# A change to a kernel

A Trainium2 kernel in Tile. Each change is traced through the code before it is run; then its result is given, and at the end why.

## The inputs

From the reference program:

~~~python
D_MODEL = 1024
BATCH = 1
SEQ = 512
DEPTH = 2
HEAD_DIM = 64
NSA_Q_HEADS = 8
NSA_KV_HEADS = 2
NSA_GROUP = NSA_Q_HEADS // NSA_KV_HEADS
CMP_LEN = 32
CMP_STRIDE = 16
CMP_HIDDEN = 128
SEL_LEN = 64
SEL_TOP_N = 16
WINDOW = 512
ATTN_Q_BLOCK = 128
SEL_Q_BLOCK = 32
N_BRANCHES = 3
GMLP_GROUPS = 8
GMLP_HEAD_DIM = 64
GMLP_CHUNK = 128
CONV_WIDTH = 3
FFN_HIDDEN = -(-8 * D_MODEL // (3 * 256)) * 256
Q_DIM = NSA_Q_HEADS * HEAD_DIM
KV_DIM = NSA_KV_HEADS * HEAD_DIM
GATE_DIM = NSA_Q_HEADS * N_BRANCHES
GMLP_DIM = GMLP_GROUPS * GMLP_HEAD_DIM
IN0_DIM = Q_DIM + 6 * KV_DIM + GATE_DIM + 2 * GMLP_DIM
MIX0_DIM = Q_DIM + GMLP_DIM
ALPHA = (2 * DEPTH) ** 0.25
BETA = (8 * DEPTH) ** -0.25
N_EVEN = (DEPTH + 1) // 2
N_ODD = DEPTH // 2
LN_EPS = 1e-5
NEG_INF = -1e30
FORCE_SCORE = 1e4
kernel_name = "hybrid_nsa_gmlp_shortconv_deepnorm_adaln"
_drawn_inputs = setup_inputs
def setup_inputs(seed: int = 0) -> dict:
    key = jax.random.key(seed)
    ks = jax.random.split(key, 24)
    f32 = jnp.float32
    nrm = lambda k, shape, s: jax.random.normal(k, shape, f32) * s
    D = D_MODEL
    return {
        "x": nrm(ks[0], (BATCH, SEQ, D), 1.0),
        "c": nrm(ks[1], (BATCH, D), 1.0),
        "ada_w": nrm(ks[2], (DEPTH, 2, D, 3 * D), 0.1 * D ** -0.5),
        "ada_b": nrm(ks[3], (DEPTH, 2, 3 * D), 0.01),
        "ln_g": 1.0 + nrm(ks[4], (DEPTH, 2, D), 0.01),
        "ln_b": nrm(ks[5], (DEPTH, 2, D), 0.01),
        "even_w_in": nrm(ks[6], (N_EVEN, D, IN0_DIM), D ** -0.5),
        "even_cmp_pos": nrm(ks[7], (N_EVEN, 2, CMP_LEN, HEAD_DIM), 0.02),
        "even_cmp_w1": nrm(ks[8], (N_EVEN, 2, CMP_LEN * HEAD_DIM, CMP_HIDDEN), (CMP_LEN * HEAD_DIM) ** -0.5),
        "even_cmp_w2": nrm(ks[9], (N_EVEN, 2, CMP_HIDDEN, HEAD_DIM), CMP_HIDDEN ** -0.5),
        "even_gmlp_norm_g": 1.0 + nrm(ks[10], (N_EVEN, GMLP_GROUPS, GMLP_HEAD_DIM), 0.01),
        "even_gmlp_ws": nrm(ks[11], (N_EVEN, GMLP_GROUPS, GMLP_CHUNK, GMLP_CHUNK), GMLP_CHUNK ** -0.5),
        "even_gmlp_bs": 1.0 + nrm(ks[12], (N_EVEN, GMLP_GROUPS, GMLP_CHUNK), 0.01),
        "even_w_out": nrm(ks[13], (N_EVEN, MIX0_DIM, D), BETA * MIX0_DIM ** -0.5),
        "odd_w_in": nrm(ks[14], (N_ODD, D, 3 * D), D ** -0.5),
        "odd_conv_w": nrm(ks[15], (N_ODD, CONV_WIDTH, D), CONV_WIDTH ** -0.5),
        "odd_w_out": nrm(ks[16], (N_ODD, D, D), BETA * D ** -0.5),
        "ffn_w_in": nrm(ks[17], (DEPTH, D, 2 * FFN_HIDDEN), D ** -0.5),
        "ffn_w_out": nrm(ks[18], (DEPTH, FFN_HIDDEN, D), BETA * FFN_HIDDEN ** -0.5),
    }
def setup_inputs(seed=0):
    import zlib
    import numpy as np
    out = dict(_drawn_inputs(seed))
    spreads = {}
    factors = {'ada_b': 4.407,
     'even_cmp_pos': 64.0,
     'even_gmlp_norm_g': 64.0,
     'even_gmlp_bs': 58.862,
     'even_cmp_w1': 2.741}
    for name, (base, spread) in spreads.items():
        noise = np.random.default_rng([zlib.crc32(name.encode()), seed]).standard_normal(out[name].shape)
        drawn = base * np.exp(spread * noise) if base else spread * noise
        out[name] = __import__('jax').numpy.asarray(drawn.astype(out[name].dtype))
    for name, factor in factors.items():
        out[name] = (out[name] * factor).astype(out[name].dtype)
    return out
~~~

## The kernel

This version passes the check below. Parts that the changes do not touch are left out, as marked.

~~~python
from contextlib import ExitStack
import concourse.bass as bass
import concourse.tile as tile
from concourse import mybir
from concourse._compat import with_exitstack
F32 = mybir.dt.float32
F32R = mybir.dt.float32r
I32 = mybir.dt.int32
AF = mybir.ActivationFunctionType
ALU = mybir.AluOpType
AX = mybir.AxisListType
PSUM = bass.MemoryType.PSUM
P = 128
D = 1024
S = 512
ST = S // P
KT = D // P
HID = 2816
ALPHA = 4.0 ** 0.25
EPS = 1e-5
BIG = 1e30
NB = 31
@with_exitstack
def trunk(ctx: ExitStack, tc: tile.TileContext, x, c, ada_w, ada_b, ln_g, ln_b, even_w_in,
# ... lines 25 to 30 left out
    const = ctx.enter_context(tc.tile_pool(name="const", bufs=1))
    wp = ctx.enter_context(tc.tile_pool(name="wp", bufs=3))
    rp = ctx.enter_context(tc.tile_pool(name="rp", bufs=2))
    hp = ctx.enter_context(tc.tile_pool(name="hp", bufs=2))
    vp = ctx.enter_context(tc.tile_pool(name="vp", bufs=2))
    ps = ctx.enter_context(tc.tile_pool(name="ps", bufs=2, space=PSUM))
    pm = ctx.enter_context(tc.tile_pool(name="pm", bufs=4, space=PSUM))
    po = ctx.enter_context(tc.tile_pool(name="po", bufs=1, space=PSUM))
    def out_tile(half):
        return po.tile([P, 512], F32, name="po", tag=("po", "pv")[half])
    ones = const.tile([P, P], F32, name="ones")
    ident = const.tile([P, P], F32, name="ident")
    flag = const.tile([P, 1], F32, name="flag")
# ... lines 44 to 49 left out
    st = sp.enter_context(tc.tile_pool(name="st", bufs=6))
    xr = const.tile([P, ST, D], F32, name="xr")
    cs = const.tile([P, KT], F32, name="cs")
    nc.scalar.dma_start(cs, c[0].rearrange("(p k) -> p k", k=KT))
    act(cs, cs, AF.Silu)
    prow = st.tile([19, D], F32, name="prow", bufs=1)
    pos = st.tile([32, 2, 2, 64], F32, name="pos", bufs=1)
    bsr = st.tile([8, P], F32, name="bsr", bufs=1)
    pc = const.tile([P, KT, 19], F32, name="pc")
    posT = const.tile([P, 2, 32], F32, name="posT")
    bsT = const.tile([P, 8], F32, name="bsT")
    def params_load():
        nc.scalar.dma_start(prow[0:4, :], ln_g.rearrange("l s d -> (l s) d"))
        nc.scalar.dma_start(prow[4:8, :], ln_b.rearrange("l s d -> (l s) d"))
        nc.scalar.dma_start(prow[8:11, :], odd_conv_w[0])
        for s in range(4):
            nc.scalar.dma_start(prow[11 + 2 * s:13 + 2 * s, :],
                                ada_b[s // 2, s % 2, 0:2 * D].rearrange("(w d) -> w d", w=2))
        for cc in range(2):
            nc.scalar.dma_start(pos[:, cc, 0, :], even_cmp_pos[0, cc])
            nc.scalar.dma_start(pos[:, cc, 1, :], even_cmp_pos[0, cc])
        nc.scalar.dma_start(bsr, even_gmlp_bs[0])
    def params():
        p = ps.tile([P, KT, 19], F32, name="pt", tag="tr")
        for k in range(KT):
            nc.tensor.transpose(p[:, k, :], prow[:, k * P:(k + 1) * P], ident[:19, :19])
        dve.tensor_copy(pc, p)
    def params2():
        p = ps.tile([P, 72], F32, name="pt", tag="tr")
        for cc in range(2):
            nc.tensor.transpose(p[:, cc * 32:(cc + 1) * 32],
                                pos[:, cc].rearrange("l a d -> l (a d)"), ident[:32, :32])
        nc.tensor.transpose(p[:, 64:72], bsr, ident[:8, :8])
        dve.tensor_copy(posT, p[:, 0:64].rearrange("p (a l) -> p a l", a=2))
        dve.tensor_copy(bsT, p[:, 64:72])
    gateb = [const.tile([P, D], F32, name="gateb"), None]
    mod = [const.tile([P, 2, KT], F32, name=f"mod{s}") for s in range(4)]
    g1 = [const.tile([P, KT], F32, name=f"g1_{s}") for s in range(4)]
    b1 = [const.tile([P, KT], F32, name=f"b1_{s}") for s in range(4)]
    def ada_src(s):
        l, w = divmod(s, 2)
        return ada_w[l, w].rearrange("(p k) n -> p k n", k=KT), ada_b[l, w:w + 1, :]
    def ada_add(acc, r, k):
        if k == 0:
            dve.tensor_scalar(acc, r, cs[:, 0:1], None, op0=ALU.mult)
        else:
            dve.scalar_tensor_tensor(acc, r, cs[:, k:k + 1], acc, op0=ALU.mult, op1=ALU.add)
    def ada_steps(s, chunks, in_psum=False):
        src, bias = ada_src(s)
        steps = [(j, i) for j in chunks for i in range(4)]
        accs, raws, rows = {}, {}, {}
        def load(n):
            if n < len(steps):
                j, i = steps[n]
                r = raws[n] = vp.tile([P, 2, 512], F32, name="ar", tag="ar", bufs=2)
                nc.scalar.dma_start(r, src[:, 2 * i:2 * i + 2, j * 512:(j + 1) * 512])
        def sbuf_acc():
            return vp.tile([P, 512], F32, name="acc", tag="acc", bufs=2)
        def settle(j):
            if in_psum:
                sb = sbuf_acc()
                act(sb, accs[j], AF.Copy)
                accs[j] = sb
        def finish(j):
            acc = accs.pop(j)
            p = ps.tile([P, 512], F32, name="pa", tag="tr")
            if j < 4:
                for q in range(4):
                    nc.tensor.transpose(p[:, q * P:(q + 1) * P], acc[:, q * P:(q + 1) * P], ident)
                dve.tensor_reduce(mod[s][:, j // 2, (j % 2) * 4:(j % 2) * 4 + 4],
                                  p.rearrange("p (q n) -> p q n", q=4), axis=AX.X, op=ALU.add)
            else:
                mm(p, ones, acc, start=True, stop=True)
                dve.scalar_tensor_tensor(gateb[s % 2][:, (j - 4) * 512:(j - 3) * 512], p, 1.0,
                                         rows.pop(j), op0=ALU.add, op1=ALU.add)
# ... lines 125 to 127 left out
        for n, (j, i) in enumerate(steps):
            load(n + 1)
            if i == 0:
                accs[j] = (po.tile([P, 512], F32, name="acc", tag=("po", "pv")[j % 2])
# ... lines 132 to 140 left out
            if i == 3:
                done = j
                if j >= 4:
                    rows[j] = vp.tile([P, 512], F32, name="gb", tag="gb", bufs=1)
# ... lines 145 to 150 left out
    def mod_finish(s):
        t = vp.tile([P, KT], F32, name="mt", tag="mt")
        b = 11 + 2 * s
        dve.scalar_tensor_tensor(t, mod[s][:, 1, :], 1.0, pc[:, :, b + 1], op0=ALU.add, op1=ALU.add)
        dve.scalar_tensor_tensor(g1[s], t, -1.0, pc[:, :, s - 1], op0=ALU.mult, op1=ALU.mult)
        dve.tensor_tensor(b1[s], t, pc[:, :, 4 + s - 1], op=ALU.mult)
        dve.tensor_tensor(b1[s], b1[s], mod[s][:, 0, :], op=ALU.add)
        dve.tensor_tensor(b1[s], b1[s], pc[:, :, b], op=ALU.add)
    bg = []
    fpool = []
    def background(n=1):
        for _ in range(n):
            while bg:
                try:
                    next(bg[0])
                    break
                except StopIteration:
                    bg.pop(0)
    def drain_background():
        while bg:
            background()
    class Stream:
        def __init__(self):
            self.units, self.loaded, self.ready = [], 0, 0
            self.raw, self.hl = {}, {}
            self.wx, self.n = None, 1
        def add(self, shape, src, fold=None):
            self.units.append((shape, src, fold))
            return len(self.units) - 1
        def load(self, n):
            while self.loaded < min(n, len(self.units)):
                shape, src, _ = self.units[self.loaded]
                r = rp.tile([P] + shape, F32, name="raw", tag="raw")
                src = src if isinstance(src, list) else [(None, src)]
                for d, a in src:
                    nc.sync.dma_start(r if d is None else d(r), a)
                self.raw[self.loaded] = r
                self.loaded += 1
        def pieces(self, lo_on=None, fold_on=None):
            u = self.ready
            self.load(u + 1)
            shape, _, fold = self.units[u]
            r = self.raw.pop(u)
            w = wp
            if self.wx is not None:
                w = wp if self.n % 4 else self.wx
                self.n += 1
            hi = w.tile([P] + shape, F32R, name="hi", tag="hi")
            lo = w.tile([P] + shape, F32R, name="lo", tag="lo")
            n0 = shape[0]
            parts = [slice(q, q + n0 // 2) for q in range(0, n0, n0 // 2)]
            self.hl[u] = (hi, lo)
            self.ready += 1
            if fold is not None:
                for sl in parts:
                    for k in range(sl.start, sl.stop):
                        (fold_on or dve).tensor_tensor(r[:, k, :], r[:, k, :], gateb[fold % 2], op=ALU.mult)
                yield
            for sl in parts:
                act(hi[:, sl], r[:, sl], AF.Copy)
            yield
            for sl in parts:
                (lo_on or dve).tensor_tensor(lo[:, sl], r[:, sl], hi[:, sl], op=ALU.subtract)
            self.load(self.ready + 2)
        def convert(self, n, lo_on=None, fold_on=None):
            while self.ready < min(n, len(self.units)):
                for _ in self.pieces(lo_on, fold_on):
                    pass
        def get(self, u, ahead=2):
            self.convert(u + 1)
            if self.ready < u + 1 + ahead:
                self.convert(self.ready + 1)
            return self.hl[u]
    ws = Stream()
    def cols(w, *at):
        v = w.rearrange("(k p) n -> p k n", p=P)
        if len(at) == 1:
            return ws.add([KT, 256], v[:, :, at[0]:at[0] + 256])
        return ws.add([KT, 256], [
            ((lambda r, i=i: r[:, :, i * P:(i + 1) * P]), v[:, :, a:a + P])
            for i, a in enumerate(at)])
    def rows(w, k, s):
        return ws.add([2, D], w[k * P:(k + 2) * P, :].rearrange("(k p) n -> p k n", p=P),
                      fold=s)
    def in_tile(p, u, q, h, sl=slice(0, S), ahead=2):
        hh, hl = h
        wh, wl = ws.get(u, ahead)
        n = 3 * KT
        i = 0
        for k in range(KT):
            a, b = wh[:, k, q * P:(q + 1) * P], wl[:, k, q * P:(q + 1) * P]
            for w, m in ((a, hh), (a, hl), (b, hh)):
                mm(p[:, sl], w, m[:, k, sl], start=i == 0, stop=i == n - 1)
                i += 1
    def out_mms(p, acts, us, t, half, ks, first, last):
        ah, al = acts
        i, n = 0, 3 * len(ks)
        for k in ks:
            wh, wl = ws.hl[us[k // 2]]
            c0 = slice(half * 512, half * 512 + 512)
            a, b = ah(k, t), al(k, t)
            for s_, w in ((a, wh), (a, wl), (b, wh)):
                mm(p, s_, w[:, k % 2, c0], start=first and i == 0, stop=last and i == n - 1)
                i += 1
    def out_evac(p, t, half):
        z = xr[:, t, half * 512:half * 512 + 512]
        dve.tensor_tensor(z, z, p, op=ALU.add)
    class Norm:
        def __init__(self, s):
            self.s = s
            self.h = None
            self.rowg = self.rowb = None
            self.lows = []
        def rows(self):
            s = self.s
            l, w = divmod(s, 2)
            self.rowg = fpool[0].tile([P, D], F32, name="rowg", tag="rowg", bufs=1)
            self.rowb = fpool[0].tile([P, D], F32, name="rowb", tag="rowb", bufs=1)
            pool.dma_start(self.rowg, ln_g[l, w:w + 1, :].to_broadcast([P, D]))
            pool.dma_start(self.rowb, ln_b[l, w:w + 1, :].to_broadcast([P, D]))
            a = 1.0 if s == 3 else ALPHA
            pool.tensor_scalar(self.rowg, self.rowg, -a, None, op0=ALU.mult)
            if s != 3:
                pool.tensor_scalar(self.rowb, self.rowb, a, None, op0=ALU.mult)
        def stats(self, t, half):
            if half == 0:
                self.st = vp.tile([P, 2, 6], F32, name="bst", tag="bst", bufs=2)
            dve.bn_stats(self.st[:, half, :], xr[:, t, half * 512:half * 512 + 512])
        def rstd(self, t):
            mv = vp.tile([P, 2], F32, name="mv", tag="mv", bufs=2)
            dve.bn_aggr(mv, self.st)
            v = vp.tile([P, 1], F32, name="v", tag="nv", bufs=2)
            hv = vp.tile([P, 1], F32, name="hv", tag="nh", bufs=2)
            y = vp.tile([P, 1], F32, name="y", tag="ny", bufs=2)
            q = vp.tile([P, 1], F32, name="q", tag="nq", bufs=2)
            newton(pool, mv[:, 1:2], v, hv, y, q)
            self.mu, self.y = mv, y
            return mv, y
        def norm(self, t, mv, y):
            z = xr[:, t, :]
            if self.s == 3:
                for half in range(2):
                    zh, c = z[:, half * 512:half * 512 + 512], slice(half * 512, half * 512 + 512)
                    dve.scalar_tensor_tensor(zh, zh, mv[:, 0:1], self.rowg[:, c],
                                             op0=ALU.subtract, op1=ALU.mult)
                for half in range(2):
                    zh, c = z[:, half * 512:half * 512 + 512], slice(half * 512, half * 512 + 512)
                    dve.scalar_tensor_tensor(zh, zh, y[:, 0:1], self.rowb[:, c],
                                             op0=ALU.mult, op1=ALU.add)
                    nc.sync.dma_start(out[0, t * P:(t + 1) * P, c], zh)
                return
            dve.tensor_scalar(z, z, mv[:, 0:1], y[:, 0:1], op0=ALU.subtract, op1=ALU.mult)
        def transpose(self, t):
            if self.h is None:
                self.h = new_h()
            post = [to_h(self.h, t, self.s + 1, b) for b in range(2)]
            self.lows += [f() for f in post]
        def low(self):
            for f in self.lows:
                f()
            self.lows = []
        def transpose_half(self, t, b):
            if self.h is None:
                self.h = new_h()
            return to_h(self.h, t, self.s + 1, b)
        def residual(self, t):
            z = xr[:, t, :]
            pool.tensor_tensor(z, z, self.rowg, op=ALU.mult)
            pool.tensor_tensor(z, z, self.rowb, op=ALU.add)
    def newton(e, var, v, hv, y, q):
        e.tensor_scalar(v, var, EPS, None, op0=ALU.add)
        e.tensor_scalar(hv, var, EPS, 0.5, op0=ALU.add, op1=ALU.mult)
        e.tensor_scalar(y.bitcast(I32), v.bitcast(I32), -0.5, float(0x5f3759df),
                        op0=ALU.mult, op1=ALU.add)
        for _ in range(3):
            e.tensor_scalar(q, y, y[:, 0:1], hv[:, 0:1], op0=ALU.mult, op1=ALU.mult)
            e.tensor_scalar(y, q, 1.5, y[:, 0:1], op0=ALU.subtract, op1=ALU.mult)
    def new_h():
        return (hp.tile([P, KT, S], F32R, name="hh", tag="h"),
                hp.tile([P, KT, S], F32R, name="hl", tag="h"))
    def to_h(h, t, s, b):
        sl = slice(t * P, (t + 1) * P)
        p = ps.tile([P, 4, P], F32, name="pt", tag="tr")
# ... lines 334 to 336 left out
        def post():
            v = vp.tile([P, 4, P], F32, name="v", tag="v", bufs=2)
            for q in range(4):
                k = b * 4 + q
                if b == 0 or s > 1:
                    act(v[:, q, :], p[:, q, :], AF.Identity, scale=g1[s][:, k:k + 1],
                        bias=b1[s][:, k:k + 1])
                else:
                    dve.tensor_scalar(v[:, q, :], p[:, q, :], g1[s][:, k:k + 1],
                                      b1[s][:, k:k + 1], op0=ALU.mult, op1=ALU.add)
            act(h[0][:, b * 4:b * 4 + 4, sl], v, AF.Copy)
            return lambda: dve.tensor_tensor(
                h[1][:, b * 4:b * 4 + 4, sl], v, h[0][:, b * 4:b * 4 + 4, sl], op=ALU.subtract)
# ... lines 350 to 376 left out
    for pr in range(4):
# ... lines 378 to 385 left out
    asrc, _ = ada_src(0)
    araw, aacc = {}, {}
    def quarter_load(q):
        for w in (0, 1):
            r = araw[q, w] = st.tile([P, KT, 256], F32, name="aw")
            a = w * D + q * 256
            nc.sync.dma_start(r, asrc[:, :, a:a + 256])
    def quarter(q):
        acc = vp.tile([P, 512], F32, name="acc", tag="acc", bufs=2)
# ... lines 395 to 400 left out
        p = ps.tile([P, 4, P], F32, name="pa", tag="tr")
        for w in range(4):
            nc.tensor.transpose(p[:, w, :], acc[:, w * P:(w + 1) * P], ident)
        two = slice(2 * q, 2 * q + 2)
        m4 = vp.tile([P, 2, 2], F32, name="m4", tag="mt")
# ... lines 406 to 409 left out
        for k in (2 * q, 2 * q + 1):
            p = ps.tile([P, S], F32, name="px", tag="tr")
            v = vp.tile([P, S], F32, name="v", tag="v", bufs=2)
# ... lines 413 to 417 left out
    first = [pm.tile([P, S], F32, name="pi", tag="mm") for _ in range(4)]
    first += [out_tile(0), out_tile(1)]
    def first_mms(u, ks):
        wh, wl = ws.hl[u]
        for m in (2 * u, 2 * u + 1):
            q = m % 2
            for k in ks:
                a, b = wh[:, k, q * P:(q + 1) * P], wl[:, k, q * P:(q + 1) * P]
                for z, (w, x_) in enumerate(((a, h[0]), (a, h[1]), (b, h[0]))):
                    mm(first[m], w, x_[:, k, :], start=k == 0 and z == 0,
                       stop=k == KT - 1 and z == 2)
# ... lines 429 to 453 left out
    ep = ev.enter_context(tc.tile_pool(name="ep", bufs=1))
    qp = [ep.tile([P, S], F32R, name=f"qp{i}") for i in range(8)]
    KW = 32 + 2 * S
    khi = [ep.tile([P, KW], F32R, name=f"khi{g}") for g in range(2)]
    klo = [ep.tile([P, KW], F32R, name=f"klo{g}") for g in range(2)]
    vpk = ep.tile([P, 2, ST, 2, P], F32R, name="vpk")
    vcp = ep.tile([P, 2, P], F32R, name="vcp")
    gates = ep.tile([P, ST, 24], F32, name="gates")
    ptc = [ep.tile([P, S], F32R, name=f"ptc{i}") for i in range(2)]
    gm = ExitStack()
    gp = gm.enter_context(tc.tile_pool(name="gp", bufs=1))
    G = gp.tile([P, 2, 16, 64], F32, name="G", tag="big")
    w2 = gp.tile([P, 2, 64], F32, name="w2")
    w2v = gp.tile([P, 64], F32, name="w2v")
    ng = gp.tile([P, 512], F32, name="ng")
    wsT = gp.tile([P, 8, P], F32, name="wsT")
    hid = gp.tile([P, 2, 32], F32, name="hid")
    pb1 = gp.tile([P, 2], F32, name="pb1")
    hidv = gp.tile([P, 2, 2, 32], F32, name="hidv")
# ... lines 473 to 478 left out
    def load_w1(cc):
        w1 = gp.tile([P, 16, P], F32, name="w1", tag="u")
        nc.sync.dma_start(w1, even_cmp_w1[0, cc].rearrange("(r p) n -> p r n", p=P))
        return w1
# ... lines 483 to 489 left out
    def compress_in(cc, p):
        for par in range(2):
            for g in range(2):
                src = p[g * 64:(g + 1) * 64, :].rearrange("p (n r two) -> p two r n", r=8, two=2)
                for hf in range(2):
                    o = G[par * 64:(par + 1) * 64, cc, hf * 8:hf * 8 + 8, g * NB:g * NB + NB]
                    act(o, src[:, par, :, hf:hf + NB], AF.Copy)
    def evac_k(br, p):
        off = 32 + br * S
        o = slice(off, off + S)
        ab = [(slice(g * 64, g * 64 + 64), slice(64 - g * 64, 128 - g * 64)) for g in range(2)]
        for g, (a, b) in enumerate(ab):
            for d in (a, b):
                act(khi[g][d, o], p[a, :], AF.Copy)
        for g, (a, b) in enumerate(ab):
            for d in (a, b):
                dve.tensor_tensor(klo[g][d, o], p[a, :], khi[g][a, o], op=ALU.subtract)
    def evac_q(mt, p):
        ab = [(slice(hf * 64, hf * 64 + 64), slice(64 - hf * 64, 128 - hf * 64))
              for hf in range(2)]
        for hf, (a, b) in enumerate(ab):
            act(qp[2 * mt + hf][a, :], p[a, :], AF.Copy, scale=-0.125)
        for hf, (a, b) in enumerate(ab):
            qt = qp[2 * mt + hf]
            dve.scalar_tensor_tensor(qt[b, :], p[a, :], -0.125, qt[a, :],
                                     op0=ALU.mult, op1=ALU.subtract)
# ... lines 516 to 523 left out
    def compress(cc, w1):
        p = ps.tile([P, 64], F32, name="pc1", tag="tr")
        for r in range(16):
            mm(p, w1[:, r, :], G[:, cc, r, :], start=r == 0, stop=r == 15)
        dve.tensor_copy(pb1[:, cc:cc + 1], p[:, 62:63])
        src = p[:, 0:62].rearrange("p (g n) -> p g n", g=2)
        if cc == 0:
            act(hid[:, :, :NB], src, AF.Gelu_apprx_tanh, bias=pb1[:, 0:1])
        else:
            for dup in range(2):
                act(hidv[:, :, dup, :NB], src, AF.Gelu_apprx_tanh, bias=pb1[:, 1:2])
    def compress_k():
        p = ps.tile([P, 2, 32], F32, name="pk", tag="tr")
        mm(p.rearrange("p g n -> p (g n)"), w2.rearrange("p a d -> p (a d)"),
           hid.rearrange("p g n -> p (g n)"), start=True, stop=True)
        for g in range(2):
            act(khi[g][:, 0:32], p[:, g, :], AF.Copy)
            dve.tensor_tensor(klo[g][:, 0:32], p[:, g, :], khi[g][:, 0:32], op=ALU.subtract)
    def compress_v():
        p = ps.tile([64, 2, 64], F32, name="pv", tag="tr")
        for g in range(2):
            mm(p[:, g, :], hidv[:, g].rearrange("p a n -> p (a n)"), w2v, start=True, stop=True)
        act(vcp[0:64, :, 0:64], p, AF.Copy)
        dve.tensor_tensor(vcp[0:64, :, 64:128], p, vcp[0:64, :, 0:64], op=ALU.subtract)
# ... lines 548 to 550 left out
    for q in range(2):
        p = pm.tile([P, S], F32, name="pi", tag="mm")
# ... lines 553 to 558 left out
    def s_major(units, n, evac, between=None):
        tiles = [pm.tile([P, n], F32, name="pi", tag="mm") for _ in range(ST)]
# ... lines 561 to 575 left out
    def evac_v(t, p):
        src = p.rearrange("p (b n) -> p b n", b=2)[:, :, 0:P].rearrange(
            "p b (g d) -> p b g d", g=2)
        act(vpk[:, :, t, :, 0:64], src, AF.Copy)
        dve.tensor_tensor(vpk[:, :, t, :, 64:128], src, vpk[:, :, t, :, 0:64], op=ALU.subtract)
        dve.tensor_copy(gates[:, t, :], p[:, 280:304])
    v = gp.tile([P, ST, 512], F32, name="vv", tag="big")
    nm8 = gp.tile([P, 8], F32, name="nm8")
    nt = [gp.tile([P, ST, 8], F32, name=f"nt{i}") for i in range(4)]
    def evac_w(t, p):
# ... lines 586 to 588 left out
        dve.tensor_reduce(nm8, v3, axis=AX.X, op=ALU.add)
        dve.tensor_scalar(nm8, nm8, 1.0 / 64, None, op0=ALU.mult)
        dve.tensor_tensor(v3, v3, nm8.unsqueeze(2).to_broadcast([P, 8, 64]), op=ALU.subtract)
        sq = vp.tile([P, 512], F32, name="sq", tag="v", bufs=2)
# ... lines 593 to 599 left out
    def var_w(t):
        dve.tensor_reduce(nt[0][:, t, :], sqs.pop(t).rearrange("p (g d) -> p g d", g=8),
                          axis=AX.X, op=ALU.add)
# ... lines 603 to 619 left out
    def after_first():
        compress(1, w1)
        compress_k()
        wsm = gp.tile([P, 8, P], F32, name="wsm", tag="u")
        pool.dma_start(wsm, even_gmlp_ws[0].rearrange("g t s -> t g s"))
        pool.affine_select(wsm, wsm, pattern=[[0, 8], [-1, P]], base=0,
                           channel_multiplier=1, compare_op=ALU.is_ge, fill=0.0)
        for t in range(ST):
            pool.tensor_scalar(xr[:, t, :], xr[:, t, :], ALPHA, None, op0=ALU.mult)
        return wsm
    box = []
    s_major(e_w, 512, evac_w, lambda: box.append(after_first()))
    def turn():
        compress_v()
        for b in range(2):
            p = ps.tile([P, 4, P], F32, name="pw", tag="tr")
            for q in range(4):
                nc.tensor.transpose(p[:, q, :], box[0][:, b * 4 + q, :], ident)
            act(wsT[:, b * 4:b * 4 + 4, :], p, AF.Copy)
        norm_w()
        box.append(gp.tile([P, ST, 512], F32, name="u", tag="u"))
# ... lines 641 to 643 left out
    for g in range(8):
        p = pm.tile([P, ST, 64], F32, name="pg", tag="mm")
# ... lines 646 to 650 left out
    gh = wp.tile([P, 4, S], F32R, name="gh", tag="hi")
    gl_ = wp.tile([P, 4, S], F32R, name="gl", tag="lo")
    for t in range(ST):
        p = ps.tile([P, 4, P], F32, name="pu", tag="tr")
# ... lines 655 to 660 left out
    ap = ev.enter_context(tc.tile_pool(name="ap", bufs=2))
    mstrip = ap.tile([P, S], F32, name="mstrip", bufs=1)
    cmask = ap.tile([P, ST, 32], F32, name="cmask", bufs=1)
# ... lines 664 to 671 left out
    act(gates, gates, AF.Tanh, scale=0.5)
    dve.tensor_scalar(gates, gates, 0.5, 0.5, op0=ALU.mult, op1=ALU.add)
    gc0 = gates[:, 0, :].rearrange("p (h b) -> p h b", b=3)[:, :, 0]
    dve.tensor_scalar(gc0, gc0, flag[:, 0:1], None, op0=ALU.mult)
    def qk(o, q, g, c0, c1):
        for z, kk in enumerate((khi[g], klo[g])):
            mm(o, q, kk[:, c0:c1], start=z == 0, stop=z == 1)
    class Item:
        def __init__(self, pe=None, post=None, bank=None):
            self.pe, self.post, self.bank = pe, post, bank
    def unit_a(i, g, un):
        L = (i + 1) * P
        ms = mstrip[:, S - L:S]
        def mask_max(o, src, msk, m):
            dve.tensor_tensor_reduce(out=o, in0=src, in1=msk, scale=1.0, scalar=3e38,
                                     op0=ALU.add, op1=ALU.min, accum_out=m)
        def init():
            if i == 0:
                un.sc = ap.tile([P, 4, 2, P], F32, name="sc0", tag="sc0")
            else:
                un.sc = hp.tile([P, 4, 2, L], F32, name="sc", tag="h")
            un.scc = ap.tile([P, 4, 32], F32, name="scc", tag="scc")
            un.nmx = ap.tile([P, 4, 3], F32, name="nmx", tag="nmx")
            un.ls = ap.tile([P, 4, 2], F32, name="ls", tag="ls")
            un.lc = ap.tile([P, 4], F32, name="lc", tag="lc")
            un.parts = {}
            if i == 3:
                un.pc = pm.tile([P, 4, 32], F32, name="pcm", tag="mm")
                for r in range(4):
                    qk(un.pc[:, r, :], qp[g * 4 + r][:, i * P:(i + 1) * P], g, 0, 32)
        def init_post():
            if i == 3:
                for r in range(4):
                    mask_max(un.scc[:, r, :], un.pc[:, r, :], cmask[:, i, :], un.nmx[:, r, 0:1])
        def head(r):
            q = qp[g * 4 + r][:, i * P:(i + 1) * P]
            pa = pm.tile([P, S], F32, name="pa", tag="mm")
            if i == 0:
                for z, kk in enumerate((khi[g], klo[g])):
                    mm(pa[:, 0:320].rearrange("p (b n) -> p b n", b=2), q,
                       kk[:, 0:1024].rearrange("p (b n) -> p b n", b=2)[:, :, 0:160],
                       start=z == 0, stop=z == 1)
                un.parts[r] = (pa[:, 0:32], pa[:, 32:160], pa[:, 192:320])
            else:
                pb = pm.tile([P, S], F32, name="pb", tag="mm")
                if i == 3:
                    qk(pa, q, g, 32, 32 + S)
                    un.parts[r] = (None, pa, pb)
                else:
                    qk(pa[:, 0:32 + L], q, g, 0, 32 + L)
                    un.parts[r] = (pa[:, 0:32], pa[:, 32:32 + L], pb[:, 0:L])
                qk(pb[:, 0:L], q, g, 32 + S, 32 + S + L)
        def head_post(r):
            parts = un.parts.pop(r)
            for b in (0, 1):
                mask_max(un.sc[:, r, b, :], parts[1 + b], ms, un.nmx[:, r, 1 + b:2 + b])
                o = un.sc[:, r, b, :]
                act(o, o, AF.Exp, scale=-1.0, bias=un.nmx[:, r, 1 + b:2 + b],
                    accum_out=un.ls[:, r, b:b + 1])
            if i != 3:
                mask_max(un.scc[:, r, :], parts[0], cmask[:, i, :], un.nmx[:, r, 0:1])
            if r == 3:
                dve.tensor_tensor(un.scc, un.scc, un.nmx[:, :, 0:1].to_broadcast([P, 4, 32]),
                                  op=ALU.subtract)
                act(un.scc, un.scc, AF.Exp, scale=-1.0)
            if r:
                weigh(r - 1)
        def weigh(r):
            l = un.ls[:, r, :]
            o = g * 12 + r * 3
            dve.reciprocal(l, l)
            dve.tensor_tensor(l, l, gates[:, i, o + 1:o + 3], op=ALU.mult)
            for b in (0, 1):
                o = un.sc[:, r, b, :]
                pool.tensor_scalar(o, o, un.ls[:, r, b:b + 1], None, op0=ALU.mult)
        def last():
            dve.tensor_reduce(un.lc, un.scc, axis=AX.X, op=ALU.add)
            weigh(3)
            dve.reciprocal(un.lc, un.lc)
            gv = gates[:, i, g * 12:(g + 1) * 12].rearrange("p (r b) -> p r b", b=3)[:, :, 0]
            dve.tensor_tensor(un.lc, un.lc, gv, op=ALU.mult)
            dve.tensor_tensor(un.scc, un.scc, un.lc.unsqueeze(2).to_broadcast([P, 4, 32]),
                              op=ALU.mult)
        return ([Item(init, init_post)]
                + [Item(lambda r=r: head(r), lambda r=r: head_post(r)) for r in range(4)]
                + [Item(None, last)])
    mixh, mixl = {}, {}
    def unit_b(i, g, un):
        kbs = [(b, kb) for kb in range(i + 1) for b in range(2)]
        n = len(kbs)
        banks, done = {}, []
        def turn_c():
            p = banks["c"] = ps.tile([32, S], F32, name="ptc", tag="tr")
            for r in range(4):
                nc.tensor.transpose(p[:, r * P:(r + 1) * P], un.scc[:, r, :], ident)
        def post_c():
            p, tcx = banks.pop("c"), ptc[g]
            act(tcx[0:32, :], p, AF.Copy)
            dve.tensor_tensor(tcx[32:64, :], p, tcx[0:32, :], op=ALU.subtract)
            done.append("c")
        def turn(x):
            b, kb = kbs[x]
            p = banks[x] = ps.tile([P, 4, P], F32, name="ptp", tag="tr")
            for r in range(4):
                nc.tensor.transpose(p[:, r, :], un.sc[:, r, b, kb * P:(kb + 1) * P], ident)
            values()
        def post(x):
            pf = banks.pop(x).rearrange("p r q -> p (r q)")
            th = ap.tile([P, S], F32R, name="th", tag="th")
            tl = ap.tile([P, S], F32R, name="tl", tag="tl")
            act(th, pf, AF.Copy)
            dve.tensor_tensor(tl, pf, th, op=ALU.subtract)
            done.append((x, th, tl))
        def values():
            for d in done:
                if d == "c":
                    un.o = po.tile([P, S], F32, name="pvo", tag="pv")
                    mm(un.o, vcp[:, g, :], ptc[g], start=True, stop=False)
                    continue
                x, th, tl = d
                b, kb = kbs[x]
                w = vpk[:, b, kb, g, :]
                mm(un.o, w, th, start=False, stop=False)
                mm(un.o, w, tl, start=False, stop=x == n - 1)
            done.clear()
        def fin():
            tmp = vp.tile([64, S], F32, name="tmp", tag="v", bufs=2)
            act(tmp, un.o[64:128, :], AF.Copy)
            mixf = vp.tile([P, 2, P], F32, name="mixf", tag="v", bufs=2)
            for hf in range(2):
                pv_ = un.o[0:64, :].rearrange("p (a b q) -> p b a q", b=2, q=P)[:, hf]
                tv_ = tmp.rearrange("p (a b q) -> p b a q", b=2, q=P)[:, hf]
                dve.tensor_tensor(mixf[hf * 64:hf * 64 + 64], pv_, tv_, op=ALU.add)
            if g == 0:
                mixh[i] = ap.tile([P, 4, P], F32R, name="mixh", tag="mixh", bufs=1)
                mixl[i] = ap.tile([P, 4, P], F32R, name="mixl", tag="mixl", bufs=1)
            two = slice(2 * g, 2 * g + 2)
            act(mixh[i][:, two, :], mixf, AF.Copy)
            dve.tensor_tensor(mixl[i][:, two, :], mixf, mixh[i][:, two, :], op=ALU.subtract)
        return ([Item(turn_c, post_c)]
                + [Item(lambda x=x: turn(x), lambda x=x: post(x)) for x in range(n)]
                + [Item(values), Item(values, fin)])
    norm = Norm(0)
    def piece(t, half, acts, us, then=None):
        box = []
        def pe():
            box.append(po.tile([P, 512], F32, name="po", tag="po"))
            out_mms(box[0], acts, us, t, half, range(4), True, True)
        def post():
            out_evac(box[0], t, half)
            if then:
                then()
        return Item(pe, post, "po")
    def gm_piece(t, half):
        return piece(t, half, (lambda k, t: gh[:, k, t * P:(t + 1) * P],
                               lambda k, t: gl_[:, k, t * P:(t + 1) * P]), e_o[0:2])
    def at_piece(t, half):
        def then():
            norm.stats(t, half)
            if half:
                norm.pend = norm.rstd(t)
        return piece(t, half, (lambda k, t: mixh[t][:, k, :], lambda k, t: mixl[t][:, k, :]),
                     e_o[2:4], then)
    def tr_items(t):
        items = []
        for b in range(2):
            box = []
            items.append(Item(lambda b=b, box=box: box.append(norm.transpose_half(t, b)),
                              lambda box=box: box[0]()()))
        return items
    def norm_item(t):
        return Item(None, lambda: norm.norm(t, *norm.pend))
    def conv_items():
        gen = ws.pieces(fold_on=pool)
        return [Item(None, lambda gen=gen: next(gen, None)) for _ in range(3)]
    def merge(*lists):
        items = []
        for n, l in enumerate(lists):
            items += [((x + 0.5) / len(l), n, f) for x, f in enumerate(l)]
        return [f for _, _, f in sorted(items, key=lambda z: z[:2])]
    def run(items):
        prev = None
        for it in items:
            if prev and prev.bank and prev.bank == it.bank:
                prev.post()
                prev = None
            if it.pe:
                it.pe()
            if prev and prev.post:
                prev.post()
            prev = it
        if prev and prev.post:
            prev.post()
    class Unit:
        pass
    order = [(i, g) for i in (3, 2, 1, 0) for g in (0, 1)]
    uns = [Unit() for _ in order]
    gms = [gm_piece(t, half) for t in range(ST) for half in range(2)]
    ats = lambda t: [at_piece(t, half) for half in range(2)]
    extra = {0: gms[:4], 1: gms[4:], 2: conv_items() + conv_items(),
             3: ats(3), 4: [norm_item(3)], 5: ats(2), 6: [norm_item(2)],
             7: ats(1) + tr_items(3), 8: [norm_item(1)] + tr_items(2)}
    ws.convert(e_o[1] + 1, fold_on=pool)
    items = []
    for k in range(9):
        a = unit_a(*order[k], uns[k]) if k < 8 else []
        b = unit_b(*order[k - 1], uns[k - 1]) if k else []
        items += a[:1] + merge(a[1:], b, extra[k])
    run(items)
    norm.first = slice(256, 512)
    norm.second = slice(0, 256)
    norm.hooks = {0: [lambda: run(ats(0))],
                  1: [lambda: norm.norm(0, *norm.pend), lambda: norm.transpose(1), norm.low],
                  3: [lambda: norm.transpose(0), norm.low]}
    def tail_norm(acts, us, norm):
        ws.get(us[-1], 0)
        pend, conv = None, ()
        for t in range(ST):
            pp = [out_tile(half) for half in range(2)]
            if t == 0:
                for half in range(2):
                    out_mms(pp[half], acts, us, t, half, range(3), True, False)
            for half in range(2):
                if t == 0:
                    out_mms(pp[half], acts, us, t, half, [3], False, True)
                else:
                    out_mms(pp[half], acts, us, t, half, range(4), True, True)
                out_evac(pp[half], t, half)
                norm.stats(t, half)
                if half == 0 and t:
                    norm.norm(t - 1, *pend)
                    norm.low()
            pend = norm.rstd(t)
            if t == 2 and ws.ready < min(us[-1] + 3, len(ws.units)):
                conv = ws.pieces()
                next(conv)
            if t == 3:
                list(conv)
            if t and norm.s != 3:
                norm.transpose(t - 1)
        norm.norm(3, *pend)
        norm.low()
    def start_in(units, norm):
        tiles = []
        for i, (u, q) in enumerate(units):
            p = pm.tile([P, S], F32, name="pi", tag="mm")
            in_tile(p, u, q, norm.h, norm.first, min(i, 1))
            tiles.append(p)
            for f in norm.hooks.get(i, ()):
                f()
            background()
        return tiles
    def tail_hooks(norm):
        norm.first, norm.second = slice(0, 256), slice(256, 512)
        norm.hooks = {1: [lambda: norm.transpose(3), norm.low]}
    ev.close()
    fp = ctx.enter_context(tc.tile_pool(name="fp", bufs=2))
    fpool.append(fp)
    gateb[1] = fp.tile([P, D], F32, name="gateb1", bufs=1)
    ws.wx = ctx.enter_context(tc.tile_pool(name="wx", bufs=1))
    def new_act():
        return (fp.tile([P, 4, S], F32R, name="ah", tag="ah"),
                fp.tile([P, 4, S], F32R, name="al", tag="al"))
    def acts_of(a):
        return (lambda k, t: a[0][:, k, t * P:(t + 1) * P],
                lambda k, t: a[1][:, k, t * P:(t + 1) * P])
    def split(f, a, k):
        act(a[0][:, k, :], f, AF.Copy)
        dve.tensor_tensor(a[1][:, k, :], f, a[0][:, k, :], op=ALU.subtract)
    def out_chunk(a, us, n):
        ws.get(us[-1], 0)
        for t in range(ST):
            if t % 2 == 0:
                ws.get(us[-1], 4 - len(us))
            for half in range(2):
                p = out_tile(half)
                out_mms(p, acts_of(a), us, t, half, range(n), True, True)
                out_evac(p, t, half)
            background()
    def run_ffn(s, prev, cfg):
        sizes, starts, ins, outs = cfg
        norm = Norm(s)
# ... lines 954 to 956 left out
        for ci in range(6):
            acts[ci] = new_act()
            for pr in range(sizes[ci] // 2):
# ... lines 960 to 970 left out
                for q in range(4):
# ... lines 972 to 979 left out
                    else:
                        p = pm.tile([P, S], F32, name="pi", tag="mm")
                        early = s == 1 and ci == 1 and pr == 0 and q < 2
                        in_tile(p, u, q % 2, prev.h, ahead=1 if early else 3)
                    if q < 2:
                        f = fp.tile([P, S], F32, name="sg", tag="sg", bufs=3)
# ... lines 986 to 1001 left out
    def run_odd(s, prev):
        norm = Norm(s)
        acts = {}
        bg.append(ada_steps(3, (4, 5)))
        for pr in range(4):
# ... lines 1007 to 1016 left out
            for q in range(6):
# ... lines 1018 to 1022 left out
                else:
                    p = pm.tile([P, S], F32, name="pi", tag="mm")
                    in_tile(p, u, q % 2, prev.h, ahead=3)
                if q < 2:
                    f = fp.tile([P, S + 2], F32, name="cz", tag="cz", bufs=2)
# ... lines 1028 to 1030 left out
                elif q < 4:
                    f = cz[q - 2]
                    dve.tensor_tensor(f[:, 2:], f[:, 2:], p, op=ALU.mult)
                    y = fp.tile([P, S], F32, name="y", tag="sg", bufs=3)
# ... lines 1035 to 1054 left out
_INS = ["x", "c", "ada_w", "ada_b", "ln_g", "ln_b", "even_w_in", "even_cmp_pos",
        "even_cmp_w1", "even_cmp_w2", "even_gmlp_norm_g", "even_gmlp_ws", "even_gmlp_bs",
        "even_w_out", "odd_w_in", "odd_conv_w", "odd_w_out", "ffn_w_in", "ffn_w_out"]
_OUTS = [((1, S, D), "float32")]
def kernel(**inputs):
# ... lines 1060 to 1066 left out
    for name in _INS:
        a = _np.ascontiguousarray(inputs[name])
        arrays[f"in_{name}_dram"] = a
        args.append(nc.dram_tensor(f"in_{name}_dram", a.shape, _mybir.dt.from_np(a.dtype),
                                   kind="ExternalInput").ap())
    for i, (shape, dtype) in enumerate(_OUTS):
        dt = _mybir.dt.from_np(_np.dtype(dtype))
        args.append(nc.dram_tensor(f"out_{i}_dram", shape, dt, kind="ExternalOutput").ap())
# ... lines 1075 to 1079 left out
~~~

## The check

Each version is built for the chip and then run in the instruction-level simulator with its race detector on. The run must end, and the outputs must be finite and agree with the reference within bounds. A version can fail by a data race, a semaphore race, a deadlock, NaN or inf, wrong values, a read of memory that it has not written, or a refusal by the build. The simulator fills memory that was never written with NaN and refuses most reads of bytes that still belong to an earlier tile. Tile gives a tile its slot at its first write; tiles of one tag take their slots in the order in which the code first writes them, while other ready work may be reordered; a deadlock over slots is found when the kernel is built. The race detector takes semaphore waits and drains, with what follows from them, as order. Queue order serves between TensorE's matmuls and transposes, except in the row-tile case below; on another engine it does not order a compute instruction's write after an earlier compute instruction's read, whatever the distance. It also counts as data races, when nothing orders them, two engines on one PSUM bank and 32-partition quadrant, reads included; two matmuls from different row tiles of one tiling mode into one bank and quadrant; and two Pool instructions in which different Q7 cores both read or both write the same 16 partitions, the cores being counted from each operand's start partition. A wait on an engine's compute instruction covers its earlier compute instructions. Most reads of SBUF or PSUM bytes last written under another tensor's name are refused, padding included.

## Change 1, to the kernel above

~~~diff
--- before.py
+++ after.py
@@ -173,7 +173,7 @@
         def __init__(self):
             self.units, self.loaded, self.ready = [], 0, 0
             self.raw, self.hl = {}, {}
-            self.wx, self.n = None, 1
+            self.wx, self.n = None, 0
         def add(self, shape, src, fold=None):
             self.units.append((shape, src, fold))
             return len(self.units) - 1
@@ -188,30 +188,30 @@
                 self.loaded += 1
         def pieces(self, lo_on=None, fold_on=None):
             u = self.ready
+            self.ready += 1
             self.load(u + 1)
             shape, _, fold = self.units[u]
             r = self.raw.pop(u)
-            w = wp
-            if self.wx is not None:
-                w = wp if self.n % 4 else self.wx
-                self.n += 1
-            hi = w.tile([P] + shape, F32R, name="hi", tag="hi")
-            lo = w.tile([P] + shape, F32R, name="lo", tag="lo")
             n0 = shape[0]
             parts = [slice(q, q + n0 // 2) for q in range(0, n0, n0 // 2)]
-            self.hl[u] = (hi, lo)
-            self.ready += 1
             if fold is not None:
                 for sl in parts:
                     for k in range(sl.start, sl.stop):
                         (fold_on or dve).tensor_tensor(r[:, k, :], r[:, k, :], gateb[fold % 2], op=ALU.mult)
                 yield
+            w = wp
+            if self.wx is not None:
+                w = self.wx if self.n % 4 == 1 else wp
+                self.n += 1
+            hi = w.tile([P] + shape, F32R, name="hi", tag="hi")
+            lo = w.tile([P] + shape, F32R, name="lo", tag="lo")
+            self.hl[u] = (hi, lo)
             for sl in parts:
                 act(hi[:, sl], r[:, sl], AF.Copy)
             yield
             for sl in parts:
                 (lo_on or dve).tensor_tensor(lo[:, sl], r[:, sl], hi[:, sl], op=ALU.subtract)
-            self.load(self.ready + 2)
+            self.load(u + 3)
         def convert(self, n, lo_on=None, fold_on=None):
             while self.ready < min(n, len(self.units)):
                 for _ in self.pieces(lo_on, fold_on):
@@ -692,8 +692,7 @@
                 un.sc = hp.tile([P, 4, 2, L], F32, name="sc", tag="h")
             un.scc = ap.tile([P, 4, 32], F32, name="scc", tag="scc")
             un.nmx = ap.tile([P, 4, 3], F32, name="nmx", tag="nmx")
-            un.ls = ap.tile([P, 4, 2], F32, name="ls", tag="ls")
-            un.lc = ap.tile([P, 4], F32, name="lc", tag="lc")
+            un.ls = ap.tile([P, 4, 3], F32, name="ls", tag="ls")
             un.parts = {}
             if i == 3:
                 un.pc = pm.tile([P, 4, 32], F32, name="pcm", tag="mm")
@@ -721,37 +720,34 @@
                     qk(pa[:, 0:32 + L], q, g, 0, 32 + L)
                     un.parts[r] = (pa[:, 0:32], pa[:, 32:32 + L], pb[:, 0:L])
                 qk(pb[:, 0:L], q, g, 32 + S, 32 + S + L)
+        def exp(o, r, b):
+            act(o, o, AF.Exp, scale=-1.0, bias=un.nmx[:, r, b:b + 1],
+                accum_out=un.ls[:, r, b:b + 1])
         def head_post(r):
             parts = un.parts.pop(r)
-            for b in (0, 1):
-                mask_max(un.sc[:, r, b, :], parts[1 + b], ms, un.nmx[:, r, 1 + b:2 + b])
-                o = un.sc[:, r, b, :]
-                act(o, o, AF.Exp, scale=-1.0, bias=un.nmx[:, r, 1 + b:2 + b],
-                    accum_out=un.ls[:, r, b:b + 1])
+            for b in (1, 2):
+                mask_max(un.sc[:, r, b - 1, :], parts[b], ms, un.nmx[:, r, b:b + 1])
+                exp(un.sc[:, r, b - 1, :], r, b)
             if i != 3:
                 mask_max(un.scc[:, r, :], parts[0], cmask[:, i, :], un.nmx[:, r, 0:1])
-            if r == 3:
-                dve.tensor_tensor(un.scc, un.scc, un.nmx[:, :, 0:1].to_broadcast([P, 4, 32]),
-                                  op=ALU.subtract)
-                act(un.scc, un.scc, AF.Exp, scale=-1.0)
-            if r:
-                weigh(r - 1)
-        def weigh(r):
-            l = un.ls[:, r, :]
-            o = g * 12 + r * 3
+            exp(un.scc[:, r, :], r, 0)
+            if r == 2:
+                weigh(0)
+        def weigh(z):
+            two = slice(2 * z, 2 * z + 2)
+            l = un.ls[:, two, :]
+            o = g * 12 + 6 * z
             dve.reciprocal(l, l)
-            dve.tensor_tensor(l, l, gates[:, i, o + 1:o + 3], op=ALU.mult)
-            for b in (0, 1):
-                o = un.sc[:, r, b, :]
-                pool.tensor_scalar(o, o, un.ls[:, r, b:b + 1], None, op0=ALU.mult)
+            dve.tensor_tensor(l, l, gates[:, i, o:o + 6].rearrange("p (r b) -> p r b", b=3),
+                              op=ALU.mult)
+            for r in (2 * z, 2 * z + 1):
+                act(un.sc[:, r, 0, :], un.sc[:, r, 0, :], AF.Copy, scale=un.ls[:, r, 1:2])
+                dve.tensor_scalar(un.sc[:, r, 1, :], un.sc[:, r, 1, :], un.ls[:, r, 2:3], None,
+                                  op0=ALU.mult)
         def last():
-            dve.tensor_reduce(un.lc, un.scc, axis=AX.X, op=ALU.add)
-            weigh(3)
-            dve.reciprocal(un.lc, un.lc)
-            gv = gates[:, i, g * 12:(g + 1) * 12].rearrange("p (r b) -> p r b", b=3)[:, :, 0]
-            dve.tensor_tensor(un.lc, un.lc, gv, op=ALU.mult)
-            dve.tensor_tensor(un.scc, un.scc, un.lc.unsqueeze(2).to_broadcast([P, 4, 32]),
-                              op=ALU.mult)
+            weigh(1)
+            pool.tensor_tensor(un.scc, un.scc, un.ls[:, :, 0:1].to_broadcast([P, 4, 32]),
+                               op=ALU.mult)
         return ([Item(init, init_post)]
                 + [Item(lambda r=r: head(r), lambda r=r: head_post(r)) for r in range(4)]
                 + [Item(None, last)])
@@ -777,8 +773,8 @@
             values()
         def post(x):
             pf = banks.pop(x).rearrange("p r q -> p (r q)")
-            th = ap.tile([P, S], F32R, name="th", tag="th")
-            tl = ap.tile([P, S], F32R, name="tl", tag="tl")
+            pr = vp.tile([P, 2, S], F32R, name="pr", tag="ar", bufs=2)
+            th, tl = pr[:, 0, :], pr[:, 1, :]
             act(th, pf, AF.Copy)
             dve.tensor_tensor(tl, pf, th, op=ALU.subtract)
             done.append((x, th, tl))
@@ -803,8 +799,8 @@
                 tv_ = tmp.rearrange("p (a b q) -> p b a q", b=2, q=P)[:, hf]
                 dve.tensor_tensor(mixf[hf * 64:hf * 64 + 64], pv_, tv_, op=ALU.add)
             if g == 0:
-                mixh[i] = ap.tile([P, 4, P], F32R, name="mixh", tag="mixh", bufs=1)
-                mixl[i] = ap.tile([P, 4, P], F32R, name="mixl", tag="mixl", bufs=1)
+                mixh[i] = ap.tile([P, 4, P], F32R, name="mixh", tag="mixh")
+                mixl[i] = ap.tile([P, 4, P], F32R, name="mixl", tag="mixl")
             two = slice(2 * g, 2 * g + 2)
             act(mixh[i][:, two, :], mixf, AF.Copy)
             dve.tensor_tensor(mixl[i][:, two, :], mixf, mixh[i][:, two, :], op=ALU.subtract)
@@ -841,14 +837,9 @@
         return items
     def norm_item(t):
         return Item(None, lambda: norm.norm(t, *norm.pend))
-    def conv_items():
-        gen = ws.pieces(fold_on=pool)
-        return [Item(None, lambda gen=gen: next(gen, None)) for _ in range(3)]
-    def merge(*lists):
-        items = []
-        for n, l in enumerate(lists):
-            items += [((x + 0.5) / len(l), n, f) for x, f in enumerate(l)]
-        return [f for _, _, f in sorted(items, key=lambda z: z[:2])]
+    def conv_items(**kw):
+        gen = ws.pieces(**kw)
+        return [Item(None, lambda: next(gen, None)) for _ in range(3)]
     def run(items):
         prev = None
         for it in items:
@@ -867,22 +858,34 @@
     order = [(i, g) for i in (3, 2, 1, 0) for g in (0, 1)]
     uns = [Unit() for _ in order]
     gms = [gm_piece(t, half) for t in range(ST) for half in range(2)]
-    ats = lambda t: [at_piece(t, half) for half in range(2)]
-    extra = {0: gms[:4], 1: gms[4:], 2: conv_items() + conv_items(),
-             3: ats(3), 4: [norm_item(3)], 5: ats(2), 6: [norm_item(2)],
-             7: ats(1) + tr_items(3), 8: [norm_item(1)] + tr_items(2)}
+    ats = {t: [at_piece(t, half) for half in range(2)] for t in range(ST)}
     ws.convert(e_o[1] + 1, fold_on=pool)
+    c2, c3 = conv_items(lo_on=pool, fold_on=pool), conv_items(lo_on=pool, fold_on=pool)
+    cg = conv_items(lo_on=pool)
+    tr = {t: tr_items(t) for t in range(ST)}
+    fills = [[gms[0:1], gms[1:2]],
+             [gms[2:3], gms[3:4]],
+             [gms[4:5], gms[5:6] + c2[:1] + c3[:1]],
+             [gms[6:7], gms[7:8] + c2[1:] + c3[1:]],
+             [[], ats[3][:1]],
+             [ats[3][1:] + cg, ats[2][:1]],
+             [[norm_item(3)] + ats[2][1:], []],
+             [ats[1][:1], [norm_item(2)] + ats[1][1:]]]
     items = []
-    for k in range(9):
-        a = unit_a(*order[k], uns[k]) if k < 8 else []
+    for k in range(8):
+        a = unit_a(*order[k], uns[k])
         b = unit_b(*order[k - 1], uns[k - 1]) if k else []
-        items += a[:1] + merge(a[1:], b, extra[k])
+        n = len(b)
+        items += a[:2] + fills[k][0] + a[2:3] + fills[k][1]
+        items += b[:n // 3] + a[3:4] + b[n // 3:2 * n // 3] + a[4:5]
+        items += b[2 * n // 3:2 * n // 3 + 1] + a[5:] + b[2 * n // 3 + 1:]
+    items += [norm_item(1)] + tr[3] + tr[2] + unit_b(*order[7], uns[7])
     run(items)
     norm.first = slice(256, 512)
     norm.second = slice(0, 256)
-    norm.hooks = {0: [lambda: run(ats(0))],
-                  1: [lambda: norm.norm(0, *norm.pend), lambda: norm.transpose(1), norm.low],
-                  3: [lambda: norm.transpose(0), norm.low]}
+    norm.hooks = {0: [lambda: run(ats[0])],
+                  1: [lambda: run(tr[1])],
+                  2: [lambda: norm.norm(0, *norm.pend), lambda: run(tr[0])]}
     def tail_norm(acts, us, norm):
         ws.get(us[-1], 0)
         pend, conv = None, ()
~~~

### Trace

**Step 1. Hunks in order.**
- `Stream.__init__`: `self.n` starts at 0.
- `pieces`: `self.ready += 1` moves to the top. The `hi`/`lo` tiles and `self.hl[u]` come after the fold's `yield`. `wx` is chosen at `n % 4 == 1`. The closing prefetch is `load(u + 3)`.
- `unit_a.init`: `ls` becomes [P,4,3] and `lc` goes.
- `head_post`, `weigh`, `last`: one `exp` per branch with `accum_out`; weights in pairs of heads on ScalarE and VectorE, and `scc` for all four heads at once on Pool.
- `unit_b.post`: `th`, `tl` become halves of one `vp` tile, tag "ar".
- `mixh`, `mixl`: two slots each.
- Items: `merge` goes; `conv_items(**kw)`, `fills` and new slicing of `a` and `b`; hooks move.

**Step 2. Can `get` return a missing `hl[u]` now that `ready` leads it?** Between the first and second `next` of a folded unit, `hl[u]` is absent. `c2[:1]` and `c3[:1]` run in loop 2 and their rest in loop 3. The first reader is `ats[3][:1]` in loop 4. In `tail_norm`, `next(conv)` at t=2 and `list(conv)` at t=3 surround only `out_mms` on `us`, already fetched by `ws.get(us[-1], 0)`. No printed reader falls in the gap.

**Step 3. Do the interleaved generators keep their units and raw slots?** `u = self.ready` runs at the first `next`: c2 takes e_o[2], c3 takes e_o[3], and cg takes the following unit, F0. After `convert(e_o[1] + 1)` the prefetch has loaded through e_o[3], which fills the two "raw" slots. c2 ends with `load(u + 3)`, which loads F0 over e_o[2]'s raw after its last reads are emitted. c3 does the same for F1, and cg for F2. With `ready` at u+2 during c2, the old expression would have loaded one unit too many; `u + 3` avoids that.

**Step 4. Are the "hi" slots free when c2 and c3 write?** `wp` holds three: `gh`, e_o[0] and e_o[1], all read by the gm pieces. `gms[7:8] + c2[1:] + c3[1:]` puts the last piece first, and `run` issues its matmuls before the c2 post. e_o[2], e_o[3] and F0 then replace the three.

**Step 5. Does the `wx` phase starve a slot?** cg runs with `wx` None, so `n` stays 0. Then F1 takes wp, F2 wx, F3, F4 and F5 wp, F6 wx. F1 replaces e_o[2] and F3 replaces e_o[3], both last read by `ats[0]` in hook 0. F4 replaces F0, F5 replaces F1, F6 replaces F2. In steady state each unit takes the slot of the unit four before, which serves `ahead=3` with four live units. At i=0, `get(F0, 0)` finds F0 ready and converts nothing; at i=1, after the hook, F1 converts. If F0 was converted at i=0 before, the count after that call agrees, so later folds with `gateb[1]` are not brought forward by printed lines.

**Step 6. Is the new softmax the same value?** Scores are negated with the mask added, and `mask_max` keeps the minimum. `exp` computes exp(−x + nmx), which equals exp(−(x − nmx)). A fully masked row gives −1e30 + 1e30 = 0 and exp 1, finite; its gate is multiplied by `flag`. `accum_out` sums all 32 columns, as the removed `tensor_reduce` did. For i=3, `init_post` writes `scc` and `nmx[:, r, 0]` before `head_post(0)`, since init's post runs after head 0's pe.

**Step 7. Indices of `weigh`.** For z=0, `l = ls[:, 0:2, :]` and the gates start at g*12; for z=1, rows 2:4 start at g*12+6. Each run of six views as [2,3] with b=0 compressed, 1 and 2 the others, matching `ls` columns 0, 1, 2. `weigh(0)` follows r=2, so rows 0 and 1 are filled in all three columns. `weigh(1)` sits in `last`, after `head_post(3)`. No `ls` column is read unwritten.

**Step 8. Operand legality.** The Copy with `scale=un.ls[:, r, 1:2]` is a [P,1] SBUF scale; the Trainium skill gives ACTIVATE immediates or per-partition pointers for scale. Pool touches `scc`, `ls`, `r`, `hi`, `lo` and `gateb`, all SBUF and all starting at partition 0, so each core stays on its own partitions.

**Step 9. The "ar" tile.** [P,2,512] of four-byte elements equals the tag's size. `post(x)` needs the tile of x−2 free; `values()` inside `turn(x)` issued that unit's matmuls earlier. Could an unfinished `ada_steps` hold a slot? `gateb[1]` does not yet exist, and the attention list calls no `background`. The state of `bg` here is partly left out; nothing printed leaves a generator open.

**Step 10. PSUM.** In "mm", loop 0 issues pc, pa, pb (three), then `init_post` frees pc before head 1. Loop 4 has an empty first fill, so head 0 and head 1 hold 2+2 = 4 banks; `head0.post` and `head1.post` are issued before head 2. In k=0, heads 2 and 3 adjoin, again four. In "tr", one post lags one turn, so two banks. For i=0 `b` has five items: `b[:1]`, head 2, `b[1:3]`, head 3, `b[3:4]`, last, `b[4:]`; post_c precedes post(0), and the stop matmul precedes `fin`.

**Step 11. `mixh` and the norm order.** mixh[1], first written in loop 5, takes mixh[3]'s slot, last read by `ats[3][1:]` earlier in loop 5. mixh[0] in loop 7 takes mixh[2]'s, last read in loop 6. mixh[2] is complete at loop 4's final `fin`, whose post runs when loop 5 starts, before `ats[2][:1]`. `norm_item(3)` precedes `ats[2][1:]`, and `norm_item(2)`'s post precedes that of `ats[1][1]`, so `pend` is never overwritten early. `tr[3]` and `tr[2]` write `h` after loop 6 read the last `sc` of tag "h".

**Step 12. Hook 0 after `ev.close()`.** `ats[0]` reads mixh[0] from a closed pool. Later `fp` tiles may overlap it and wait for its release. Its matmuls read mixh, mixl and e_o weights, all produced earlier, so a later Pool writer waiting on them closes no printed cycle. `ap` loses 8 KiB of `th`/`tl` and gains 4 KiB.

**Step 13. Forecast.** No fault follows from any step. The riskiest new access is `pr` in "ar", closed by `values()` in `turn(x)`; the moved `wx` phase is closed by its period of four. The remaining risk lies in left-out background and FFN lines. The version is expected to pass.

Verdict before the run: it passes the check (chance of passing: 86 in 100).

### Result

The version passed the check.

## Why change 1 passed

A near version deadlocked:

~~~text
DeadlockException: Deadlock detected!
Tile raw_2341 (needed by I-2342, InstDMACopy from kernel.py::186) is waiting for a slot of tag 'raw' (without tag= or offset=, a tile's tag is its name) of pool 'rp' (bufs=2); all of that tag's slots are held by raw_1995, raw_2008.
Tile mixh_2126 (needed by I-2128, InstActivation from kernel.py::805) is waiting for a slot of tag 'mixh' (without tag= or offset=, a tile's tag is its name) of pool 'ap' (bufs=1); all of that tag's slots are held by mixh_1732.
Tile ptp_2182 (needed by I-2183, InstMatmult from kernel.py::772) is waiting for a slot of tag 'tr' of pool 'ps' (bufs=2); all of that tag's slots are held by ptc_2167, ptp_2175.
[cut]
~~~

From that version to this one:

~~~diff
--- before.py
+++ after.py
@@ -774,6 +774,6 @@
         def post(x):
             pf = banks.pop(x).rearrange("p r q -> p (r q)")
-            th = ap.tile([P, S], F32R, name="th", tag="th")
-            tl = ap.tile([P, S], F32R, name="tl", tag="tl")
+            pr = vp.tile([P, 2, S], F32R, name="pr", tag="ar", bufs=2)
+            th, tl = pr[:, 0, :], pr[:, 1, :]
             act(th, pf, AF.Copy)
             dve.tensor_tensor(tl, pf, th, op=ALU.subtract)
@@ -800,6 +800,6 @@
                 dve.tensor_tensor(mixf[hf * 64:hf * 64 + 64], pv_, tv_, op=ALU.add)
             if g == 0:
-                mixh[i] = ap.tile([P, 4, P], F32R, name="mixh", tag="mixh", bufs=1)
-                mixl[i] = ap.tile([P, 4, P], F32R, name="mixl", tag="mixl", bufs=1)
+                mixh[i] = ap.tile([P, 4, P], F32R, name="mixh", tag="mixh")
+                mixl[i] = ap.tile([P, 4, P], F32R, name="mixl", tag="mixl")
             two = slice(2 * g, 2 * g + 2)
             act(mixh[i][:, two, :], mixf, AF.Copy)
~~~

The weakest place is the lifetime of `mixh[3]`. `fills` puts `ats[3][:1]` in loop 4 and `ats[3][1:]` in loop 5. `fin` of unit (2, 0), where `g == 0`, first writes `mixh[2]` at the end of loop 3. Two generations are therefore live together. `mixh[i] = ap.tile([P, 4, P], F32R, name="mixh", tag="mixh")` takes the pool's `bufs=2`, and so does `mixl`. The third, `mixh[1]`, comes at the end of loop 5, after the last reader of `mixh[3]`.

The near version kept `bufs=1`. Its message has mixh_2126, for an InstActivation, waiting for a slot held by mixh_1732. By the code these are likely `mixh[2]` and `mixh[3]`. The last reader, `ats[3][1:]`, comes after loop 4's transposes. ptp_2182 waits there for "tr" banks held by ptc_2167 and ptp_2175, whose evacuations come after the blocked activation. The raw_2341 wait is likely a consequence.

The rule is the stated one on slots, confirmed by the message: a tile gets its slot at its first write, so a tag needs as many slots as generations that overlap. In the kernel before change 1 one slot sufficed, because `3: ats(3)` was merged into loop 3 ahead of that `fin`.

The trace in hindsight. The forecast was right. Step 11 decided it: with two slots, `mixh[1]` reuses the slot of `mixh[3]` after `ats[3][1:]`, and `mixh[0]` that of `mixh[2]` after `ats[2][1:]`. It did not set the first write of `mixh[2]` in loop 3 against the reads in loops 4 and 5, which is what makes one slot fatal.

Step 9 rested on left-out lines that decide the state of `bg`, and steps 5 and 12 partly on left-out FFN lines. The pass settles those doubts for the build and the simulator; a chip was not run.

To carry over. When a schedule change moves the readers of a tagged tile past the first write of its next generation, count the generations live together against that tag's `bufs`, and check whether the last reader stands behind work that waits on that write.
